# A change to a kernel

A Trainium2 kernel in raw Bass. Each change is traced through the code before it is run; then its result is given, and at the end why.

## The inputs

From the reference program:

~~~python
D_MODEL = 1024
BATCH = 1
SEQ = 1024
DEPTH = 1
HEAD_DIM = 64
N_ATT_HEADS = 6
N_KV_GROUPS = 2
ATT_WIDTH = N_ATT_HEADS * HEAD_DIM
KV_WIDTH = N_KV_GROUPS * HEAD_DIM
N_IDX_HEADS = 8
IDX_DIM = 32
TOPK_MAX = 256
Q_BLOCK = 128
CONV_CHANNELS = 384
SHORT_CONV_K = 3
N_CROSS_HEADS = 4
CROSS_WIDTH = N_CROSS_HEADS * HEAD_DIM
MEM_LEN = 256
N_BRANCHES = 3
D_FF = 2816
FFN_CONV_K = 3
ROPE_THETA = 500000.0
ROPE_FRACTION = 4
NORM_EPS = 1e-6
PROJ_SIZES = (ATT_WIDTH, KV_WIDTH, KV_WIDTH, N_IDX_HEADS * IDX_DIM, IDX_DIM, N_IDX_HEADS,
              3 * CONV_CHANNELS, CROSS_WIDTH, N_BRANCHES * D_MODEL)
PROJ_WIDTH = sum(PROJ_SIZES)
N_MIXERS = 2
N_MEM = 256
MEM_HEADS = 4
MEM_HD = 64
SB_HEADS = 12
SB_HD = 64
SB_BLOCK = 128
HG_HEADS = 6
HG_DK = 128
HG_DV = 128
HG_CHUNK = 64
D_FF_2 = 4 * D_MODEL
D_MIX = SB_HEADS * SB_HD + MEM_HEADS * MEM_HD
SB_PROJ = 3 * SB_HEADS * SB_HD + MEM_HEADS * MEM_HD
N_LAYERS_A = (DEPTH + N_MIXERS - 1) // N_MIXERS
LN_EPS = 1e-5
def setup_inputs(seed=0):
    out = dict(first_inputs(seed))
    for name, value in second_inputs(seed + 1).items():
        if name != "x":
            out[name + "_2"] = value
    return out
def setup_inputs(seed=0):
    import zlib
    import numpy as np
    out = dict(_drawn_inputs(seed))
    spreads = {}
    factors = {'b_gate': 8.0, 'g_mem': 8.0, 'g_ffn': 4.074, 'g_final': 2.702, 'ln_ffn_b_2': 2.782}
    for name, (base, spread) in spreads.items():
        noise = np.random.default_rng([zlib.crc32(name.encode()), seed]).standard_normal(out[name].shape)
        drawn = base * np.exp(spread * noise) if base else spread * noise
        out[name] = __import__('jax').numpy.asarray(drawn.astype(out[name].dtype))
    for name, factor in factors.items():
        out[name] = (out[name] * factor).astype(out[name].dtype)
    return out
~~~

## The kernel

This version passes the check below. Parts that the changes do not touch are left out, as marked.

~~~python
from contextlib import ExitStack
import numpy as np
import concourse.bass as bass
from concourse import mybir
F32 = mybir.dt.float32
F32R = mybir.dt.float32r
ACT = mybir.ActivationFunctionType
ALU = mybir.AluOpType
AX = mybir.AxisListType
P = 128
S = 1024
D = 1024
KB = D // P
TB = S // P
MEM = 256
HD = 64
ATT_H, GROUPS = 6, 2
IDX_H, IDX_D = 8, 32
TOPK = 256
# ... lines 20 to 26 left out
SCALE = HD ** -0.5
IDX_SCALE = (IDX_H * IDX_D) ** -0.5
NEG = -1e30
TAKEN = -3e38
# ... lines 31 to 42 left out
T_FF = T_WO + KB
FULL, REST = FB // FG, FB % FG
# ... lines 45 to 54 left out
FF_USES = 2 * FG + KB
U_KV2 = T_FF + FULL * FF_USES
# ... lines 57 to 63 left out
for _name, _n in (("g_mix", KB), ("g_mem", KB), ("g_ffn", KB), ("g_final", KB), ("ln1_g", KB),
                  ("ln1_b", KB), ("ln2_g", KB), ("ln2_b", KB), ("b_gate", 3 * KB), ("taps_short", 9),
                  ("pick_wi", IDX_H), ("taps_ff", 6 * FB)):
    SMALL[_name] = _at
# ... lines 68 to 75 stand in the diff
HEAD_STEPS = 12
PAIR_STEPS = 2 * HEAD_STEPS
STICK_STEPS = SB_H * HEAD_STEPS
TURN_LAG, PV_LAG = 6, 8
STRIPS = 7
# ... lines 81 to 87 left out
    for _n in range(24):
# ... lines 89 to 98 left out
def score_at(i):
    return P * (i * (i + 1) // 2)
# ... lines 101 to 104 left out
def build(nc, io, out):
    with ExitStack() as ctx:
        base = (nc.sbuf_base + 31) // 32 * 32
        def at(name, shape, dtype, kib):
            return nc.alloc_sbuf_tensor_at(name, shape, dtype, offset=base + int(kib * 1024))
        def sem(name):
            return ctx.enter_context(nc.semaphore(name))
        def pair(name):
            return [sem(f"{name}{s}") for s in range(2)]
# ... lines 114 to 118 left out
        T = at("T", [P, 4, S], F32, 88)
        mats = {name: at(name, [P, P], F32, 104 + 0.5 * n) for n, name in enumerate(MATRICES)}
        ident, ones = mats["ident"], mats["ones"]
# ... lines 122 to 125 left out
        Y0 = 112
        k_f = at("k_f", [P, S], F32, Y0)
        q_f = at("q_f", [P, 3, S], F32, Y0 + 4)
        v_f = at("v_f", [P, TB, P], F32, Y0 + 16)
        score = at("score", [P, score_at(TB)], F32, Y0 + 20)
# ... lines 131 to 145 left out
        qi_hi, qi_lo = (at(n, [P, 2, IDX_S], F32R, 88 + 6 * m) for m, n in enumerate(("qi_hi", "qi_lo")))
        ki_hi, ki_lo = (at(n, [P, S], F32R, Y0 + 98 + 4 * m) for m, n in enumerate(("ki_hi", "ki_lo")))
        stack_in = at("stack_in", [P, 4 * STACK], F32, Y0 + 36)
        stack_mats = at("stack_mats", [P, 4, STACK], F32R, Y0 + 106)
        ki_stack = at("ki_stack", [P, S], F32R, Y0 + 46)
        qi_stack = at("qi_stack", [P, IDX_H, IDX_S], F32R, Y0 + 50)
        yc_hi = at("yc_hi", [P, 3, S], F32R, Y0 + 74)
# ... lines 153 to 161 stand in the diff
        qc2_f = at("qc2_f", [P, 2, S], F32, Y0 + 38)
        y2_f = at("y2_f", [P, KB, S], F32, Y0 + 38)
        qs_hi, qs_lo, ks = (at(n, [P, 3, S], F32R, Y0 + 12 * m) for m, n in enumerate(("qs_hi", "qs_lo", "ks")))
# ... lines 165 to 169 left out
        out_low = at("out_low", [HD, 2, 512], F32, Y0 + 104)
        stay = [at(f"stay{n}", [P, 512], F32, kib) for n, kib in enumerate((96, 98, 100, 102, 107, Y0 + 36, Y0 + 108))]
# ... lines 172 to 175 left out
        row_max, neg_max = tiny[:, 0:8], tiny[:, 8:16]
        row_sum, inv_sum = tiny[:, 16:24], tiny[:, 24:32]
# ... lines 178 to 181 left out
        dense = ctx.enter_context(nc.psum_tensor("dense", [P, 2, S], F32))
        side = ctx.enter_context(nc.psum_tensor("side", [P, 2, S], F32))
        weights_loaded = [sem(f"weights_loaded{r}") for r in range(RAW)]
        weights_rounded, weights_split = sem("weights_rounded"), sem("weights_split")
        tile_done, first_done = sem("tile_done"), sem("first_of_two_done")
        sums_free = pair("sums_free")
        consts_in, tables_in, x_back, out_stored = sem("consts_in"), sem("tables_in"), sem("x_back"), sem("out_stored")
        x_loaded = [sem(f"x_loaded{c}") for c in range(4)]
        mem_loaded, mem2_loaded = sem("mem_loaded"), sem("mem2_loaded")
        met = {e: sem(f"met_{e}") for e in ("pe", "act", "dve")}
        squares, squares_used = sem("squares_ready"), sem("squares_used")
        sum_ready, own_ready = sem("sum_ready"), sem("own_sums_ready")
        std_ready, diag_ready, spread_ready = sem("std_ready"), sem("diagonals_ready"), sem("spread_ready")
        scaled, shifted = sem("scaled_ready"), sem("shifted_ready")
        centred = sem("centred_ready")
        parts = {n: (sem(n + "_rounded"), sem(n + "_split")) for n in (
            "h", "mem", "ym", "yc", "ya", "merged", "h2", "hidden", "x2", "mem2", "y2", "x3", "hidden2")}
        yc_ready = sem("conv_out_ready")
        turned, roped, turn_free = sem("proj_turned"), sem("proj_rotated"), pair("turn_free")
        idx_round, idx_split, stacked, stack_copied = (sem("index_rounded"), sem("index_split"), sem("index_stacked"),
                                                       sem("index_stack_copied"))
        idx_ready, rel_ready, rel_used = sem("index_products"), sem("relu_ready"), sem("relu_used")
# ... lines 204 to 209 stand in the diff
        att_sums, att_free, merged_sum = sem("att_out_ready"), pair("att_out_free"), sem("merged_ready")
        tap_ready, taps_done, acted = sem("first_tap_ready"), sem("taps_done"), sem("hidden_gate_ready")
        product_ready, squared = sem("hidden_product_ready"), sem("hidden_squared")
        v_copied, v_turned, v_rounded, v_split = (sem("stick_values_copied"), sem("stick_values_turned"),
                                                  sem("stick_values_rounded"), sem("stick_values_split"))
        half_done = sem("stick_half_done")
        q_rounded, q_split, k_rounded, k_split = (sem("stick_q_rounded"), sem("stick_q_split"), sem("stick_k_rounded"),
                                                  sem("stick_k_split"))
        z_ready, stay_ready, scanned, w_ready = (sem("z_ready"), sem("stay_ready"), sem("stay_scanned"),
                                                 sem("stick_weights_ready"))
        w_turned, w_round, w_split = sem("stick_weights_turned"), sem("stick_weights_rounded"), sem("stick_weights_split")
        pv_done, low_ready, y_copied = sem("stick_pv_done"), sem("stick_low_parts_ready"), sem("stick_heads_copied")
        x_spilled, x_returned = sem("x_spilled"), [sem(f"x_returned{n}") for n in range(2)]
        spill_gate = nc.dram_tensor("spill_gate", [KB, P, S], F32).ap()
# ... lines 224 to 229 stand in the diff
            return side[:, 0, 512 * (m % 2) + c0:512 * (m % 2) + 512]
        def z_bank(n):
            return side[:, 1, 512 * (n % 2):512 * (n % 2) + chunk(n)[5]]
        def project_bank(p, c, half):
            return dense[:, 1 if p == 0 and c == 1 else 0, 512 * half:512 * half + 512]
# ... lines 235 to 242 left out
        def meet(eng, me, count):
            count[0] += 1
            eng.drain().then_inc(met[me], 1)
            for other in met:
                if other != me:
                    eng.wait_ge(met[other], count[0])
# ... lines 249 to 273 left out
        def _(pool):
            def split(t, r, loads):
                pool.wait_ge(weights_loaded[r], loads)
                pool.tensor_tensor(w_hi[:, r % 2, :], raw[:, r, :], zero[:, 0:1].broadcast_to([P, D]), ALU.add).then_inc(weights_rounded, 1)
# ... lines 278 to 281 left out
            pool.drain()
# ... lines 283 to 298 left out
            def split_part(t, part):
# ... lines 300 to 311 left out
                done = pool.tensor_tensor(w_lo[:, t % 2, half], raw[:, t % RAW, half], w_hi[:, t % 2, half].bitcast(F32),
                                          ALU.subtract)
                if part == 3:
                    done.then_inc(weights_split, 1)
            def stick_steps():
                for n in range(STICK_STEPS):
                    w, width = weights_of(n), chunk(n)[5]
                    pool.wait_ge(scanned, n + 1)
                    pool.tensor_tensor(w[:, 0:width - 1], w[:, 0:width - 1], stay[n % STRIPS][:, 1:width], ALU.mult
                                       ).then_inc(w_ready, 1)
                    if n in SPLIT_W:
# ... lines 323 to 333 stand in the diff
                pool.tensor_tensor(w_lo[:, t % 2, :], raw[:, t % RAW, :], w_hi[:, t % 2, :].bitcast(F32), ALU.subtract
                                   ).then_inc(weights_split, 1)
            split_tiles(T_KV2 + 4, T_SB + 3)
# ... lines 337 to 339 left out
        def _(pe):
            met_n, norm_n = [0], {"sq": 0, "mean": 0, "diag": 0}
# ... lines 342 to 358 left out
            def tile(t, u, hi=a_hi, lo=a_lo, blocks=KB, width=S, at_block=0, ready=None, i=0, per=(0, 0),
# ... lines 360 to 364 left out
                product(t % 2, halves(dense, s, width), hi, lo, blocks, at_block, ready).then_inc(done, 1)
# ... lines 366 to 482 left out
            def probs_turn(n, n0, blocks):
                pe.wait_ge(lg_p, n0 + n + 1)
                if n >= 2:
                    pe.wait_ge(lg_oc, n0 + n - 1)
                for b in range(blocks):
                    last = pe.transpose(dense[:, n % 2, b * P:b * P + P], T[:, n % 2, b * P:b * P + P], ident[:, :])
                last.then_inc(lg_t, 1)
            def memory(u_kv, qc, n0):
                emptied(pe, u_kv + 2)
                emptied(pe, u_kv + 3)
                for mt in range(2):
                    for j in range(2):
                        last = pe.transpose(side[:, 0, mt * MEM + j * P:mt * MEM + j * P + P],
                                            vm_t[:, j, mt * P:mt * P + P], ident[:, :])
                last.then_inc(mturned, 1)
                meet(pe, "pe", met_n)
                for n in range(TB + 2):
                    if n < TB:
                        if n >= 2:
                            pe.wait_ge(lg_exp, n0 + n - 1)
                        for h in range(4):
                            o = 512 * (h % 2) + MEM * (h // 2)
                            r = slice(HD * (h % 2), HD * (h % 2) + HD)
                            last = pe.matmul(side[:, n % 2, o:o + MEM], qc[r, h // 2, n * P:n * P + P], km_f[r, h // 2, :],
                                             start=h < 2, stop=True, skip_group_check=True)
                        last.then_inc(lg_ready, 1)
                    if 1 <= n <= TB:
                        probs_turn(n - 1, n0, KB)
                    if n >= 2:
                        b = n - 2
                        pe.wait_ge(lg_tc, n0 + b + 1)
                        for h in range(4):
                            q = 2 * (h % 2) + h // 2
                            for mt in range(2):
                                last = pe.matmul(dense[:, b % 2, h * P:h * P + P], vm_f[:, mt, h // 2 * P:h // 2 * P + P],
                                                 T[:, 2 + b % 2, (2 * q + mt) * P:(2 * q + mt) * P + P],
                                                 start=h == 0 and mt == 0, stop=mt == 1, skip_group_check=True)
                        last.then_inc(lg_o, 1)
                meet(pe, "pe", met_n)
# ... lines 522 to 524 left out
            def gate_blocks(i):
                for j in range(2):
                    for c in range(4):
# ... lines 528 to 530 left out
                        else:
                            if isinstance(i, int) and j == 0:
                                pe.wait_ge(parts["yc"][1], 3)
                                pe.wait_ge(parts["ym"][1], 2)
                            tile(t, t, hi=yc_hi, lo=yc_lo, blocks=3, i=i, per=(8, 8), done=first_done)
                            if not isinstance(i, int):
                                pe.wait_ge(branch_free[j], i)
# ... lines 538 to 564 stand in the diff
                t = T_ATT + n
                tile(t, t, hi=ya_hi, lo=ya_lo, blocks=3, done=first_done)
                if n >= 2:
                    pe.wait_ge(att_free[n % 2], n // 2)
                product(t % 2, halves(side, n % 2), ya_hi, ya_lo, 3, at_block=3).then_inc(tile_done, 1)
            for n in range(KB):
                if n == 0:
                    two_tiles(T_WO, T_WO, parts["merged"][1], lag=4)
# ... lines 573 to 603 left out
            h2 = parts["h2"][1]
            hidden = parts["hidden"][1]
            repeat(pe, FULL, feed(T_FF, T_FF, 2 * FG, hidden, FG, (FF_TILES, FF_USES), h2, 0))
            for n in range(4):
                tile(T_KV2 + n, U_KV2 + n, hi=m_hi, lo=m_lo, width=MEM, ready=parts["mem2"][1] if n == 0 else None)
            feed(T_REST, U_REST, 2 * REST, hidden, REST, (0, 0), None, FULL * FG)(0, behind=squares_part)
            rms(S, begin=KB - 2)
# ... lines 611 to 617 stand in the diff
                    if half == 0:
                        pe.wait_ge(weights_split, t + 1)
                    if c == 0 and p:
                        pe.wait_ge(v_split, 2 * p - 1 + half)
# ... lines 622 to 625 left out
                o, x = project_bank(p, c, half), slice(512 * half, 512 * half + 512)
# ... lines 627 to 663 left out
            def values(u):
                head, kind, b = u // HEAD_STEPS, u % HEAD_STEPS // 4, 3 - u % 4
                c0, kb = P * b if kind < 2 else 0, b + 4 * (kind == 1)
                first = u % 4 == 0 and kind < 2
# ... lines 668 to 712 left out
        def _(act):
            met_n, norm_n = [0], {"used": 0, "own": 0, "scaled": 0}
# ... lines 715 to 755 left out
            def memory_copy(t, u, n, qc):
                act.wait_ge(tile_done, t + 1)
                dst, width = (km_f[:, n, :], MEM) if n < 2 else (vm_t[:, n - 2, :], MEM) if n < 4 else (qc[:, n - 4, :], S)
                act.activation(dst, dense[:, u % 2, 0:width], ACT.Copy).then_inc(sums_free[u % 2], 1)
            act.activation(ki_hi[:, :], ki_f[:, :], ACT.Copy).then_inc(idx_round, 1)
            for t in range(2):
                act.activation(qi_hi[:, t, :], qi_f[:, t, TOPK:S], ACT.Copy).then_inc(idx_round, 1)
            for n in range(IDX_H + 1):
                act.wait_ge(stacked, n + 1)
                act.activation(ki_stack[0:STACK, :] if n == 0 else qi_stack[0:STACK, n - 1, :],
                               side[0:STACK, n % 2, 0:S if n == 0 else IDX_S], ACT.Copy).then_inc(stack_copied, 1)
            for n in range(IDX_STEPS):
# ... lines 768 to 771 left out
                act.activation(T[:, n % 2, 0:P * (i + 1)], side[:, n % 2, 0:P * (i + 1)], ACT.Relu).then_inc(rel_ready, 1)
# ... lines 773 to 775 left out
            def memory(yf, y0, n0):
                meet(act, "act", met_n)
                for n in range(TB + 2):
                    if n < TB:
                        act.wait_ge(lg_max, n0 + n + 1)
                        if n >= 2:
                            act.wait_ge(lg_t, n0 + n - 1)
                        for q in range(4):
                            e = 4 * (n % 2) + q
                            last = act.activation(T[:, n % 2, q * MEM:q * MEM + MEM], side[:, n % 2, q * MEM:q * MEM + MEM],
                                                  ACT.Exp, bias=neg_max[:, e:e + 1], scale=SCALE,
                                                  accum_out=row_sum[:, e:e + 1])
                        last.then_inc(lg_exp, 1)
                    if 1 <= n <= TB:
                        copy_turned(n - 1, n0, S)
                    if n >= 2:
                        b = n - 2
                        act.wait_ge(lg_o, n0 + b + 1)
                        heads = dense[:, b % 2, 0:512].rearrange("p (j e q) -> p j e q", j=2, e=2)
                        for e in range(2):
                            r = slice(HD * e, HD * e + HD)
                            last = act.activation(yf[r, y0:y0 + 2, b * P:b * P + P], heads[r, :, e, :], ACT.Copy)
                        last.then_inc(lg_oc, 1)
            def copy_turned(n, n0, width):
                act.wait_ge(lg_t, n0 + n + 1)
                if n >= 2:
                    act.wait_ge(lg_o, n0 + n - 1)
                act.activation(T[:, 2 + n % 2, 0:width], dense[:, n % 2, 0:width], ACT.Copy).then_inc(lg_tc, 1)
            memory(ym_f, 0, 0)
            act.drain()
# ... lines 806 to 811 stand in the diff
                if j:
                    act.wait_ge(conv_used, j)
                act.activation(T[:, 0, :], dense[:, t % 2, :], ACT.Copy).then_inc(sums_free[t % 2], 1)
                act.wait_ge(yc_ready, j + 1)
                act.activation(yc_hi[:, j, :], T[:, 2, :], ACT.Copy).then_inc(parts["yc"][0], 1)
            def gate_blocks(i):
                first = isinstance(i, int)
                for j in range(2):
                    t = T_GATE + 4 * j
                    for c in range(3):
                        b = SMALL["b_gate"] + 3 * j + c
                        act.activation(bias_now[:, :], small[:, b:b + 1] if first else small[:, bass.ds(i * 6 + b, 1)], ACT.Copy)
                        act.drain()
# ... lines 825 to 832 left out
                        act.drain()
                        if c == 0:
                            act.dma_start(spill_gate[bass.ds(i * 2 + j, 1)].rearrange("a p s -> p (a s)")
                                          if not first else spill_gate[j], T[:, j, :]).then_inc(gate_spilled[j], 16)
                    act.wait_ge(part_ready, i * 2 + (j + 1))
                    act.dma_start(spill_part[bass.ds(i * 2 + j, 1)].rearrange("a p s -> p (a s)")
                                  if not first else spill_part[j], gates[:, 2 * j, :]).then_inc(part_spilled[j], 16)
# ... lines 840 to 843 left out
            meet(act, "act", met_n)
            def fetch(j):
                act.dma_start(back[:, 2 * (j % 2), :], spill_gate[j]).then_inc(fetched[j % 2], 16)
# ... lines 847 to 871 stand in the diff
                    fetch(j + 2)
                act.activation(a_hi[:, j, :], T[:, j % 2, :], ACT.Copy).then_inc(parts["merged"][0], 1)
                if j in (KB // 2 - 2, KB - 2):
                    half = slice(0, KB // 2) if j < KB // 2 else slice(KB // 2, KB)
# ... lines 876 to 880 left out
            act.activation(m_hi[:, :, :], m_in[:, :, :], ACT.Copy).then_inc(parts["mem2"][0], 1)
            def gated(i, t0, n_f, f0, per):
                cols = SMALL["taps_ff"] + 6 * f0
                act.drain()
                act.activation(taps_act[:, 0:6 * n_f], small[:, bass.ds(i * (6 * FG) + cols, 6 * n_f)]
                               if not isinstance(i, int) else small[:, cols:cols + 6 * n_f], ACT.Copy)
                act.drain()
                for f in range(n_f):
                    for c in range(2):
# ... lines 890 to 893 left out
                        if f >= 2 or not isinstance(i, int) or f0:
                            act.wait_ge(parts["hidden"][1] if c == 0 else product_ready, i * FG + (f0 + f - 1))
                        act.activation(T[:, slot, :], dense[:, u % 2, :], ACT.Copy,
                                       scale=taps_act[:, 6 * f + 3 * c + 2:6 * f + 3 * c + 3]).then_inc(tap_ready, 1)
# ... lines 898 to 900 left out
                    act.activation(b_hi[:, f, :], T[:, 2 * (f % 2), :], ACT.Copy).then_inc(parts["hidden"][0], 1)
            gu = [T_FF]
            repeat(act, FULL, lambda i: gated(i, T_FF, FG, 0, FF_TILES))
            for n in range(5):
                if n < 4:
# ... lines 906 to 909 left out
                    act.activation(w_hi[:, t % 2, :], raw[:, t % RAW, :], ACT.Copy).then_inc(weights_rounded, 1)
                if n:
                    memory_copy(T_KV2 + n - 1, U_KV2 + n - 1, n - 1, None)
# ... lines 913 to 915 left out
            root(TB, EPS_RMS)
            round_scaled(a_hi, lambda k: x_res[:, k, :], "x2")
            for n in range(2):
# ... lines 919 to 925 stand in the diff
                src, x = project_bank(p, 0, half), slice(512 * half, 512 * half + 512)
                if half:
                    act.wait_ge(tile_done, T_SB + 3 * p + 1)
                else:
                    act.wait_ge(half_done, 3 * p + 1)
                for e in range(2):
                    if 2 * p + e >= 3:
                        act.wait_ge(z_ready, HEAD_STEPS * (2 * p + e - 2))
                    for d in range(2):
                        last = act.activation(qs_hi[HD * d:HD * d + HD, (2 * p + e) % 3, x], src[HD * e:HD * e + HD, :], ACT.Copy,
                                              scale=SCALE)
# ... lines 937 to 947 left out
            def copy_values(p, half):
# ... lines 949 to 952 left out
                act.activation(sv_t[:, 512 * half:512 * half + 512], project_bank(p, 2, half), ACT.Copy).then_inc(v_copied, 1)
# ... lines 954 to 1021 left out
        def _(dve):
            met_n, norm_n = [0], {"sum": 0, "std": 0, "shift": 0}
# ... lines 1024 to 1085 left out
            dve.tensor_tensor(ki_lo[:, :], ki_f[:, :], ki_hi[:, :].bitcast(F32), ALU.subtract).then_inc(idx_split, 1)
# ... lines 1087 to 1091 left out
            for n in range(IDX_STEPS):
                i, h = TOPK // P + n // IDX_H, n % IDX_H
                w = P * (i + 1)
                sc = score[:, score_at(i):score_at(i) + w]
                dve.wait_ge(rel_ready, n + 1)
                if h == 0:
                    dve.tensor_scalar(sc, T[:, n % 2, 0:w], wi_f[:, i, h:h + 1], None, ALU.mult).then_inc(rel_used, 1)
                else:
                    dve.drain()
                    dve.scalar_tensor_tensor(sc, T[:, n % 2, 0:w], wi_f[:, i, h:h + 1], sc, ALU.mult, ALU.add
                                             ).then_inc(rel_used, 1)
            dve.drain()
# ... lines 1104 to 1106 left out
            dve.drain()
            def topk_round():
                for i in range(TOPK // P, TB):
                    dve.max(best[:, i - TOPK // P, :], score[:, score_at(i):score_at(i + 1)])
                dve.drain()
                for i in range(TOPK // P, TB):
                    sc = score[:, score_at(i):score_at(i + 1)]
                    dve.match_replace(sc, best[:, i - TOPK // P, :], sc, TAKEN)
                dve.drain()
            def memory(n0, layer):
                dve.wait_ge(mturned, layer + 1)
                dve.tensor_copy(vm_f[:, :, :], side[:, 0, 0:512].rearrange("p (m d) -> p m d", m=2))
                meet(dve, "dve", met_n)
                for n in range(TB):
                    e = 4 * (n % 2)
                    dve.wait_ge(lg_ready, n0 + n + 1)
                    dve.tensor_reduce(row_max[:, e:e + 4], side[:, n % 2, :].rearrange("p (q m) -> p q m", q=4), AX.X,
                                      ALU.max)
                    dve.drain()
                    dve.tensor_scalar(neg_max[:, e:e + 4], row_max[:, e:e + 4], -SCALE, None, ALU.mult
                                      ).then_inc(lg_max, 1)
                    dve.wait_ge(lg_exp, n0 + n + 1)
                    dve.reciprocal(inv_sum[:, e:e + 4], row_sum[:, e:e + 4])
                    dve.drain()
                    for q in range(4):
                        pq = T[:, n % 2, q * MEM:q * MEM + MEM]
                        last = dve.tensor_scalar(pq, pq, inv_sum[:, e + q:e + q + 1], None, ALU.mult)
                    last.then_inc(lg_p, 1)
            memory(0, 0)
# ... lines 1136 to 1141 stand in the diff
                    topk_round()
                emptied(dve, t)
                dve.wait_ge(tile_done, t + 2)
                dve.tensor_tensor(T[:, 1, :], dense[:, (t + 1) % 2, :], T[:, 0, :], ALU.mult
                                  ).then_inc(sums_free[(t + 1) % 2], 1)
                dve.drain().then_inc(conv_used, 1)
                dve.tensor_scalar(T[:, 2, :], T[:, 1, :], par("taps_short", 3 * j + 2), None, ALU.mult)
                for d in (1, 2):
                    dve.drain()
                    dve.scalar_tensor_tensor(T[:, 2, d:S], T[:, 1, 0:S - d], par("taps_short", 3 * j + 2 - d), T[:, 2, d:S],
                                             ALU.mult, ALU.add)
                dve.drain()
# ... lines 1154 to 1156 left out
                dve.drain().then_inc(yc_ready, 1)
                low((yc_hi[:, j, :], yc_lo[:, j, :]), j, T[:, 2, :], "yc", j + 1)
            def gate_blocks(i):
                for j in range(2):
# ... lines 1161 to 1166 left out
                    dve.wait_ge(first_done, i * 2 + (j + 1))
                    dve.tensor_tensor(g1, dense[:, (t + 3) % 2, :], g1, ALU.mult).then_inc(sums_free[(t + 3) % 2], 1)
                    dve.wait_ge(tile_done, i * 8 + (t + 4))
                    dve.tensor_tensor(g2, side[:, j, :], g2, ALU.mult).then_inc(branch_free[j], 1)
# ... lines 1171 to 1195 stand in the diff
                    t, m = T_ATT + j // 2, j // 2
                    src = dense[:, t % 2, :] if j % 2 == 0 else side[:, m % 2, :]
                    if j >= 2:
                        dve.wait_ge(parts["merged"][1], j - 1)
# ... lines 1200 to 1206 left out
                    dve.drain()
# ... lines 1208 to 1222 left out
            dve.wait_ge(parts["mem2"][0], 1)
            for k in range(KB):
                dve.tensor_tensor(m_lo[:, k, :], m_in[:, k, :], m_hi[:, k, :].bitcast(F32), ALU.subtract
                                  ).then_inc(parts["mem2"][1], 1)
# ... lines 1227 to 1235 left out
            def gated(i, t0, u0, n_f, f0, per, n0):
                cols = SMALL["taps_ff"] + 6 * f0
                dve.drain()
                dve.tensor_copy(taps_dve[:, 0:6 * n_f], small[:, bass.ds(i * (6 * FG) + cols, 6 * n_f)]
                                if not isinstance(i, int) else small[:, cols:cols + 6 * n_f])
                dve.drain()
                for f in range(n_f):
                    for c in range(2):
                        u, slot = u0 + 2 * f + c, 2 * (f % 2) + c
                        dve.wait_ge(tap_ready, i * (2 * FG) + (2 * (f0 + f) + c + 1))
                        for d in (1, 2):
# ... lines 1247 to 1249 left out
                            if d == 1:
                                dve.drain()
                        last.then_inc(sums_free[u % 2], 1)
                        dve.drain().then_inc(taps_done, 1)
                    g, v = T[:, 2 * (f % 2), :], T[:, 2 * (f % 2) + 1, :]
                    dve.wait_ge(acted, i * FG + (f0 + f + 1))
                    dve.tensor_tensor(g, g, v, ALU.mult).then_inc(product_ready, 1)
                    dve.wait_ge(parts["hidden"][0], i * FG + (f0 + f + 1))
                    dve.tensor_tensor(b_lo[:, f, :], g, b_hi[:, f, :].bitcast(F32), ALU.subtract
                                      ).then_inc(parts["hidden"][1], 1)
                down(i, t0 + 2 * n_f, u0 + 2 * n_f, per, n0)
            repeat(dve, FULL, lambda i: gated(i, T_FF, T_FF, FG, 0, FF_TILES, 12))
# ... lines 1262 to 1268 stand in the diff
            dve.drain()
            def take_q(p, half):
                src, x = project_bank(p, 0, half), slice(512 * half, 512 * half + 512)
                dve.wait_ge(q_rounded, 2 * p + half + 1)
                for e in range(2):
                    r, s = slice(HD * e, HD * e + HD), (2 * p + e) % 3
                    for d in range(2):
                        last = dve.scalar_tensor_tensor(qs_lo[HD * d:HD * d + HD, s, x], src[r, :], SCALE,
                                                        qs_hi[r, s, x].bitcast(F32), ALU.mult, ALU.subtract)
# ... lines 1278 to 1304 left out
            for n in range(STICK_STEPS + PV_LAG + 1):
                e = n - PV_LAG - 1
                if e >= 0 and group_end(e) is not None:
                    head, th = group_end(e) // 2, group_end(e) % 2
                    dve.wait_ge(low_ready, group_end(e) + 1)
                    dve.tensor_tensor(y2_f[HD * (head % 2):HD * (head % 2) + HD, head // 2, 512 * th:512 * th + 512],
                                      out_bank(th)[0:HD, :], out_low[:, th, :], ALU.add).then_inc(y_copied, 1)
                if n < STICK_STEPS:
                    _, kind, _, _, _, width = chunk(n)
                    strip, before = stay[n % STRIPS], stay[(n - 4) % STRIPS]
# ... lines 1315 to 1389 left out
        at = 0
# ... lines 1391 to 1471 left out
    for n, half in ((0, 4), (2, 8)):
# ... lines 1473 to 1512 left out
~~~

## The check

Each version is built for the chip and then run in the instruction-level simulator with its race detector on. The run must end, and the outputs must be finite and agree with the reference within bounds. A version can fail by a data race, a semaphore race, a deadlock, NaN or inf, wrong values, a read of memory that it has not written, or a refusal by the build. The simulator fills memory that was never written with NaN and refuses most reads of bytes that still belong to an earlier tile.

## Change 1, to the kernel above

~~~diff
--- before.py
+++ after.py
@@ -68,8 +68,17 @@
     _at += _n
 SMALL_N = _at
 IDX_STEPS = (TB - TOPK // P) * IDX_H
-DSA_PLAN = [(i, h) for i in range(TB) for h in range(ATT_H)]
+DSA_PLAN = [(i, g) for i in range(TB) for g in range(GROUPS)]
 DSA_STEPS = len(DSA_PLAN)
+REP = ATT_H // GROUPS
+DSA_TURNS = [(s, kb) for s, (i, g) in enumerate(DSA_PLAN) for kb in range(i + 1)]
+DSA_X0 = [DSA_TURNS.index((s, 0)) for s in range(DSA_STEPS)] + [len(DSA_TURNS)]
+DSA_LEAD, DSA_LAG, DSA_STRIPS = 2, 3, 9
+LOGITS_AT = {}
+for _n in range(REP * DSA_LEAD, REP * DSA_STEPS):
+    _s = _n // REP - DSA_LEAD
+    LOGITS_AT.setdefault(DSA_X0[_s] + (_n % REP) * (DSA_PLAN[_s][0] + 1) // REP, []).append(_n)
+DUP_AT = {DSA_X0[s]: s + DSA_LEAD + 1 for s in range(DSA_STEPS - DSA_LEAD - 1)}
 IDX_S = S - TOPK
 STACK = 3 * IDX_D
 MATRICES = ("ident", "ones", "swap_att", "swap_idx", "rep_ki", "rep_swap_ki", "causal_q", "strict_q")
@@ -153,9 +162,15 @@
         yc_lo = at("yc_lo", [P, 3, S], F32R, Y0 + 86)
         gates = at("gates", [P, 4, S], F32, Y0 + 38)
         ya_f = at("ya_f", [P, 3, S], F32, Y0 + 38)
-        ya_hi = at("ya_hi", [P, 3, S], F32R, Y0 + 50)
-        ya_lo = at("ya_lo", [P, 3, S], F32R, Y0 + 62)
-        back = at("back", [P, 4, S], F32, Y0 + 74)
+        ya_hi = at("ya_hi", [P, 3, S], F32R, Y0 + 58)
+        ya_lo = at("ya_lo", [P, 3, S], F32R, Y0 + 70)
+        back = at("back", [P, 4, S], F32, Y0 + 82)
+        k_stack = at("k_stack", [P, GROUPS, S], F32R, Y0 + 98)
+        v_stack = [at(f"v_stack{g}", [P, TB, P], F32R, Y0 + (54, 106)[g]) for g in range(GROUPS)]
+        strips = [at(f"strip{n}", [P, S], F32, 24 + 4 * n) for n in range(DSA_STRIPS)]
+        pt_hi, pt_lo = (at(n, [P, 4, REP * P], F32R, 60 + 6 * m) for m, n in enumerate(("pt_hi", "pt_lo")))
+        qd_hi, qd_lo = (at(n, [P, 3, REP, P], F32R, 72 + 4.5 * m) for m, n in enumerate(("qd_hi", "qd_lo")))
+        att_low = at("att_low", [HD, 2, REP * P], F32, 81)
         x_res = at("x_res", [P, KB, S], F32, Y0)
         b_hi = at("b_hi", [P, FG, S], F32R, Y0 + 38)
         b_lo = at("b_lo", [P, FG, S], F32R, Y0 + 54)
@@ -204,6 +219,12 @@
         mturned = sem("mem_values_turned")
         lg_ready, lg_max, lg_exp, lg_p = sem("logits_ready"), sem("row_max_ready"), sem("exp_ready"), sem("probs_ready")
         lg_t, lg_tc, lg_o, lg_oc = (sem("probs_turned"), sem("probs_copied"), sem("heads_ready"), sem("heads_copied"))
+        kv_round, kv_split, picked, masked = sem("kv_rounded"), sem("kv_split"), sem("keys_picked"), sem("masks_ready")
+        dup_round, dup_split = sem("queries_rounded"), sem("queries_split")
+        d_ready, d_max, d_exp, d_inv, d_probs = (sem("att_logits_ready"), sem("att_row_max_ready"), sem("att_exp_ready"),
+                                                 sem("att_inverse_ready"), sem("att_probs_ready"))
+        d_turned, d_round, d_split = sem("att_probs_turned"), sem("att_probs_rounded"), sem("att_probs_split")
+        d_out, d_low, d_copied = sem("att_values_done"), sem("att_low_parts_ready"), sem("att_heads_copied")
         conv_used = sem("conv_gate_used")
         part_ready, branch_free = sem("partial_ready"), pair("branch_free")
         gate_spilled, part_spilled, fetched = pair("gate_spilled"), pair("partial_spilled"), pair("fetched")
@@ -224,6 +245,12 @@
         spill_x = nc.dram_tensor("spill_x", [P, KB, S], F32).ap()
         spill_part = nc.dram_tensor("spill_part", [KB, P, S], F32).ap()
         block = ctx.enter_context(nc.Block())
+        def att_turn_bank(x):
+            return dense[:, 0, 512 * (x % 2):512 * (x % 2) + REP * P]
+        def att_out_bank(s):
+            return dense[:, 1, 512 * (s % 2):512 * (s % 2) + REP * P]
+        def group_rows(g):
+            return slice(HD * g, HD * g + HD)
         def out_bank(kind, c0=0):
             return dense[:, 1, 512 * (kind > 0) + c0:512 * (kind > 0) + 512]
         def turn_bank(m, c0=0):
@@ -323,11 +350,25 @@
                         t, part = SPLIT_W[n]
                         split_part(T_SB + t, part)
             split_tiles(RAW, T_ATT + 2)
-            for i in range(TB):
+            pool.wait_ge(picked, 1)
+            for i in range(TOPK // P, TB):
+                sc = score[:, score_at(i):score_at(i + 1)]
+                pool.tensor_scalar(sc, sc, TAKEN / 2, NEG, ALU.is_gt, ALU.mult).then_inc(masked, 1)
+            def att_low_part(i):
                 cols = slice(i * P, i * P + P)
                 pool.wait_ge(parts["ya"][0], i + 1)
                 pool.tensor_tensor(ya_lo[:, :, cols], ya_f[:, :, cols], ya_hi[:, :, cols].bitcast(F32), ALU.subtract
                                    ).then_inc(parts["ya"][1], 1)
+            for n in range(REP * DSA_STEPS):
+                s, e = n // REP, n % 8
+                w = P * (DSA_PLAN[s][0] + 1)
+                pool.wait_ge(d_inv, n + 1)
+                pool.tensor_scalar(strips[n % DSA_STRIPS][:, 0:w], strips[n % DSA_STRIPS][:, 0:w], inv_sum[:, e:e + 1], None,
+                                   ALU.mult).then_inc(d_probs, 1)
+                if n % (GROUPS * REP) == GROUPS * REP - 1 and s >= 2 * GROUPS:
+                    att_low_part(s // GROUPS - 2)
+            for i in range(TB - 2, TB):
+                att_low_part(i)
             split_tiles(T_ATT + 2, T_KV2)
             for t in range(T_KV2, T_KV2 + 4):
                 pool.wait_ge(weights_rounded, t + 1)
@@ -538,27 +579,46 @@
                             product(t % 2, halves(side, j), ym_hi, ym_lo, 2, at_block=3).then_inc(tile_done, 1)
             repeat(pe, 4, gate_blocks)
             meet(pe, "pe", met_n)
-            for n in range(DSA_STEPS + 2):
-                if n < DSA_STEPS:
-                    i, h = DSA_PLAN[n]
-                    r = slice(HD * (h // 3), HD * (h // 3) + HD)
-                    if n >= 2:
-                        pe.wait_ge(lg_max, TB + n - 1)
-                    for c in range(0, P * (i + 1), 512):
-                        e = min(P * (i + 1), c + 512)
-                        last = pe.matmul(side[:, n % 2, c:e], q_f[r, h % 3, i * P:i * P + P], k_f[r, c:e], start=True,
-                                         stop=True)
-                    last.then_inc(lg_ready, 1)
-                if 1 <= n <= DSA_STEPS:
-                    probs_turn(n - 1, TB, DSA_PLAN[n - 1][0] + 1)
+            pe.wait_ge(kv_split, 2 * GROUPS)
+            def att_logits(n):
+                s, j = n // REP, n % REP
+                i, g = DSA_PLAN[s]
+                pe.wait_ge(dup_split, s + 1)
                 if n >= 2:
-                    b = n - 2
-                    i = DSA_PLAN[b][0]
-                    pe.wait_ge(lg_tc, TB + b + 1)
-                    for kb in range(i + 1):
-                        last = pe.matmul(dense[:, b % 2, 0:P], v_f[:, kb, :], T[:, 2 + b % 2, kb * P:kb * P + P],
-                                         start=kb == 0, stop=kb == i)
-                    last.then_inc(lg_o, 1)
+                    pe.wait_ge(d_max, n - 1)
+                for c in range(0, P * (i + 1), 512):
+                    e = min(P * (i + 1), c + 512)
+                    pe.matmul(side[:, n % 2, c:e], qd_hi[:, s % 3, j, :], k_stack[:, g, c:e], start=True, stop=False)
+                    last = pe.matmul(side[:, n % 2, c:e], qd_lo[:, s % 3, j, :], k_stack[:, g, c:e], start=False, stop=True)
+                last.then_inc(d_ready, 1)
+            def att_turn(x):
+                s, kb = DSA_TURNS[x]
+                if kb == 0:
+                    pe.wait_ge(d_probs, REP * (s + 1))
+                if x >= 2:
+                    pe.wait_ge(d_split, x - 1)
+                for j in range(REP):
+                    last = pe.transpose(att_turn_bank(x)[:, j * P:j * P + P],
+                                        strips[(REP * s + j) % DSA_STRIPS][:, kb * P:kb * P + P], ident[:, :])
+                last.then_inc(d_turned, 1)
+            def att_values(x):
+                s, kb = DSA_TURNS[x]
+                i, g = DSA_PLAN[s]
+                if kb == 0 and s >= 2:
+                    pe.wait_ge(d_copied, s - 1)
+                pe.wait_ge(d_split, x + 1)
+                pe.matmul(att_out_bank(s), v_stack[g][:, kb, :], pt_hi[:, x % 4, :], start=kb == 0, stop=False)
+                pe.matmul(att_out_bank(s), v_stack[g][:, kb, :], pt_lo[:, x % 4, :], start=False, stop=kb == i
+                          ).then_inc(d_out, 1)
+            for n in range(REP * DSA_LEAD):
+                att_logits(n)
+            for x in range(len(DSA_TURNS) + DSA_LAG):
+                if x < len(DSA_TURNS):
+                    att_turn(x)
+                for n in LOGITS_AT.get(x, ()):
+                    att_logits(n)
+                if x >= DSA_LAG:
+                    att_values(x - DSA_LAG)
             meet(pe, "pe", met_n)
             pe.wait_ge(parts["ya"][1], TB)
             for n in range(KB // 2):
@@ -611,7 +671,7 @@
             two_tiles(T_MEM2, U_MEM2, parts["x2"][1])
             emptied(pe, U_MEM2)
             emptied(pe, U_MEM2 + 1)
-            memory(U_KV2, qc2_f, TB + DSA_STEPS)
+            memory(U_KV2, qc2_f, TB)
             def project(p, c, half, begin, end):
                 t = T_SB + 3 * p + c
                 if begin == 0:
@@ -806,6 +866,10 @@
             for k in range(2):
                 act.activation(ym_hi[:, k, :], ym_f[:, k, :], ACT.Copy).then_inc(parts["ym"][0], 1)
             meet(act, "act", met_n)
+            for g in range(GROUPS):
+                act.activation(k_stack[group_rows(g), g, :], k_f[group_rows(g), :], ACT.Copy).then_inc(kv_round, 1)
+            for g in range(GROUPS):
+                act.activation(v_stack[g][:, :, 0:HD], v_f[:, :, HD * g:HD * g + HD], ACT.Copy).then_inc(kv_round, 1)
             for j in range(3):
                 t = T_CONV + 3 * j
                 act.wait_ge(tile_done, t + 1)
@@ -847,25 +911,47 @@
                 act.dma_start(back[:, 2 * (j % 2) + 1, :], spill_part[j]).then_inc(fetched[j % 2], 16)
             fetch(0)
             fetch(1)
+            def att_high(i):
+                act.wait_ge(d_copied, GROUPS * (i + 1))
+                act.activation(ya_hi[:, :, i * P:i * P + P], ya_f[:, :, i * P:i * P + P], ACT.Copy).then_inc(parts["ya"][0], 1)
+            def round_queries(s):
+                i, g = DSA_PLAN[s]
+                if s >= 3:
+                    act.wait_ge(d_ready, REP * (s - 2))
+                for half in (g, 1 - g):
+                    last = act.activation(qd_hi[group_rows(half), s % 3, :, :], q_f[group_rows(g), :, i * P:i * P + P], ACT.Copy)
+                last.then_inc(dup_round, 1)
+            def exponentials(n):
+                w, e = P * (DSA_PLAN[n // REP][0] + 1), n % 8
+                act.wait_ge(d_max, n + 1)
+                act.activation(strips[n % DSA_STRIPS][:, 0:w], strips[n % DSA_STRIPS][:, 0:w], ACT.Exp, bias=neg_max[:, e:e + 1],
+                               scale=SCALE, accum_out=row_sum[:, e:e + 1]).then_inc(d_exp, 1)
+            for s in range(DSA_LEAD + 1):
+                round_queries(s)
+            for n in range(REP * DSA_LEAD):
+                exponentials(n)
+            for x in range(len(DSA_TURNS) + DSA_LAG + 1):
+                if x < len(DSA_TURNS):
+                    act.wait_ge(d_turned, x + 1)
+                    if x >= 4:
+                        act.wait_ge(d_out, x - 3)
+                    act.activation(pt_hi[:, x % 4, :], att_turn_bank(x), ACT.Copy).then_inc(d_round, 1)
+                for n in LOGITS_AT.get(x - 1, ()):
+                    exponentials(n)
+                if x in DUP_AT:
+                    round_queries(DUP_AT[x])
+                e = x - DSA_LAG - 1
+                if e >= 0 and e + 1 in DSA_X0:
+                    s = DSA_X0.index(e + 1) - 1
+                    act.wait_ge(d_out, e + 1)
+                    if s >= 2:
+                        act.wait_ge(d_copied, s - 1)
+                    act.activation(att_low[:, s % 2, :], att_out_bank(s)[HD:P, :], ACT.Copy).then_inc(d_low, 1)
+                    if s % GROUPS == 1 and s > 1:
+                        att_high(s // GROUPS - 1)
+            att_high(TB - 1)
+            meet(act, "act", met_n)
             act.dma_start(m_in[:, :, :], io["mem2_t"]).then_inc(mem2_loaded, 16)
-            for n in range(DSA_STEPS + 2):
-                if n < DSA_STEPS:
-                    w, e = P * (DSA_PLAN[n][0] + 1), n % 8
-                    act.wait_ge(lg_max, TB + n + 1)
-                    act.activation(T[:, n % 2, 0:w], T[:, n % 2, 0:w], ACT.Exp, bias=neg_max[:, e:e + 1], scale=SCALE,
-                                   accum_out=row_sum[:, e:e + 1]).then_inc(lg_exp, 1)
-                if 1 <= n <= DSA_STEPS:
-                    copy_turned(n - 1, TB, P * (DSA_PLAN[n - 1][0] + 1))
-                if n >= 2:
-                    i, h = DSA_PLAN[n - 2]
-                    r = slice(HD * (h // 3), HD * (h // 3) + HD)
-                    act.wait_ge(lg_o, TB + n - 1)
-                    act.activation(ya_f[r, h % 3, i * P:i * P + P], dense[r, n % 2, 0:P], ACT.Copy).then_inc(lg_oc, 1)
-                    if h == ATT_H - 1:
-                        act.wait_ge(lg_oc, TB + n - 1)
-                        act.activation(ya_hi[:, :, i * P:i * P + P], ya_f[:, :, i * P:i * P + P], ACT.Copy
-                                       ).then_inc(parts["ya"][0], 1)
-            meet(act, "act", met_n)
             for j in range(KB):
                 act.wait_ge(merged_sum, j + 1)
                 if j + 2 < KB:
@@ -919,7 +1005,7 @@
                 memory_copy(T_MEM2 + n, U_MEM2 + n, 4 + n, qc2_f)
             act.wait_ge(parts["x2"][1], KB)
             act.dma_start(spill_x, x_res[:, :, :]).then_inc(x_spilled, 16)
-            memory(y2_f, 6, TB + DSA_STEPS)
+            memory(y2_f, 6, TB)
             act.wait_ge(x_spilled, 16)
             meet(act, "act", met_n)
             def take_q(p, half):
@@ -1136,6 +1222,14 @@
             for k in range(2):
                 low((ym_hi[:, k, :], ym_lo[:, k, :]), k, ym_f[:, k, :], "ym", k + 1)
             meet(dve, "dve", met_n)
+            for g in range(GROUPS):
+                dve.wait_ge(kv_round, g + 1)
+                dve.tensor_tensor(k_stack[group_rows(1 - g), g, :], k_f[group_rows(g), :],
+                                  k_stack[group_rows(g), g, :].bitcast(F32), ALU.subtract).then_inc(kv_split, 1)
+            for g in range(GROUPS):
+                dve.wait_ge(kv_round, GROUPS + g + 1)
+                dve.tensor_tensor(v_stack[g][:, :, HD:P], v_f[:, :, HD * g:HD * g + HD], v_stack[g][:, :, 0:HD].bitcast(F32),
+                                  ALU.subtract).then_inc(kv_split, 1)
             for j in range(3):
                 t = T_CONV + 3 * j
                 with dve.Fori(0, 3 if j == 2 else 2):
@@ -1171,25 +1265,61 @@
                     dve.drain()
                     dve.tensor_tensor(g1, g1, g2, ALU.add).then_inc(part_ready, 1)
             repeat(dve, 4, gate_blocks)
-            sc = score[:, score_at(2):score_at(TB)]
-            dve.tensor_scalar(sc, sc, TAKEN / 2, NEG, ALU.is_gt, ALU.mult)
+            dve.drain().then_inc(picked, 1)
             meet(dve, "dve", met_n)
-            for n in range(DSA_STEPS):
-                i, e = DSA_PLAN[n][0], n % 8
+            def split_queries(s):
+                i, g = DSA_PLAN[s]
+                dve.wait_ge(dup_round, s + 1)
+                for half in (g, 1 - g):
+                    last = dve.tensor_tensor(qd_lo[group_rows(half), s % 3, :, :], q_f[group_rows(g), :, i * P:i * P + P],
+                                             qd_hi[group_rows(g), s % 3, :, :].bitcast(F32), ALU.subtract)
+                last.then_inc(dup_split, 1)
+            def mask(n):
+                s, e = n // REP, n % 8
+                i = DSA_PLAN[s][0]
                 w = P * (i + 1)
-                dve.wait_ge(lg_ready, TB + n + 1)
-                if n >= 2:
-                    dve.wait_ge(lg_t, TB + n - 1)
-                dve.tensor_tensor_reduce(out=T[:, n % 2, 0:w], in0=side[:, n % 2, 0:w],
+                dve.wait_ge(d_ready, n + 1)
+                if i >= TOPK // P:
+                    dve.wait_ge(masked, i - TOPK // P + 1)
+                if s >= 3:
+                    dve.wait_ge(d_turned, DSA_X0[s - 2])
+                dve.tensor_tensor_reduce(out=strips[n % DSA_STRIPS][:, 0:w], in0=side[:, n % 2, 0:w],
                                          in1=score[:, score_at(i):score_at(i) + w], scale=1.0, scalar=TAKEN, op0=ALU.add,
                                          op1=ALU.max, accum_out=row_max[:, e:e + 1])
                 dve.drain()
-                dve.tensor_scalar(neg_max[:, e:e + 1], row_max[:, e:e + 1], -SCALE, None, ALU.mult).then_inc(lg_max, 1)
-                dve.wait_ge(lg_exp, TB + n + 1)
-                dve.reciprocal(inv_sum[:, e:e + 1], row_sum[:, e:e + 1])
-                dve.drain()
-                dve.tensor_scalar(T[:, n % 2, 0:w], T[:, n % 2, 0:w], inv_sum[:, e:e + 1], None, ALU.mult
-                                  ).then_inc(lg_p, 1)
+                dve.tensor_scalar(neg_max[:, e:e + 1], row_max[:, e:e + 1], -SCALE, None, ALU.mult).then_inc(d_max, 1)
+            def inverse(n):
+                e = n % 8
+                dve.wait_ge(d_exp, n + 1)
+                if n >= 8:
+                    dve.wait_ge(d_probs, n - 7)
+                dve.reciprocal(inv_sum[:, e:e + 1], row_sum[:, e:e + 1]).then_inc(d_inv, 1)
+            for s in range(DSA_LEAD + 1):
+                split_queries(s)
+            for n in range(REP * DSA_LEAD + 2):
+                if n < REP * DSA_LEAD:
+                    mask(n)
+                if n >= 2:
+                    inverse(n - 2)
+            for x in range(len(DSA_TURNS) + DSA_LAG + 1):
+                if x < len(DSA_TURNS):
+                    dve.wait_ge(d_round, x + 1)
+                    dve.tensor_tensor(pt_lo[:, x % 4, :], att_turn_bank(x), pt_hi[:, x % 4, :].bitcast(F32), ALU.subtract
+                                      ).then_inc(d_split, 1)
+                for n in LOGITS_AT.get(x, ()):
+                    mask(n)
+                for n in LOGITS_AT.get(x - 2, ()):
+                    inverse(n)
+                if x in DUP_AT:
+                    split_queries(DUP_AT[x])
+                e = x - DSA_LAG - 1
+                if e >= 0 and e + 1 in DSA_X0:
+                    s = DSA_X0.index(e + 1) - 1
+                    i, g = DSA_PLAN[s]
+                    dve.wait_ge(d_low, s + 1)
+                    dve.tensor_tensor(ya_f[group_rows(g), :, i * P:i * P + P],
+                                      att_out_bank(s)[0:HD, :].rearrange("p (j q) -> p j q", j=REP),
+                                      att_low[:, s % 2, :].rearrange("p (j q) -> p j q", j=REP), ALU.add).then_inc(d_copied, 1)
             meet(dve, "dve", met_n)
             for j in range(KB + 1):
                 if j < KB:
@@ -1262,7 +1392,7 @@
             gated(0, T_REST, U_REST, REST, FULL * FG, 0, 12 + FULL * KB // 2)
             inverse_std(TB)
             scale_all(lambda k: x_res[:, k, :], lambda k: x_res[:, k, :], "g_final", "x2", a_hi, a_lo, S)
-            memory(TB + DSA_STEPS, 1)
+            memory(TB, 1)
             meet(dve, "dve", met_n)
             for n, name in enumerate(("ident", "strict_q")):
                 dve.tensor_copy(stick_mats[:, n, :], mats[name][:, :])
~~~

### Trace

1. The diff, hunk by hunk.
   - Constants: `DSA_PLAN` goes from 48 (block, head) steps to 16 (block, group) steps. `DSA_TURNS`, `DSA_X0`, `LOGITS_AT` and `DUP_AT` are new, with lead 2, lag 3 and 9 strips.
   - SBUF: `ya_hi`, `ya_lo` and `back` move. `k_stack`, `v_stack`, `strips`, `pt_*`, `qd_*` and `att_low` are new.
   - Semaphores: `kv_*`, `picked`, `masked`, `dup_*` and `d_*` are added.
   - PSUM: `att_turn_bank` is `dense[:,0]`, `att_out_bank` is `dense[:,1]`, and logits stay in `side`.
   - Pool: the score mask, the scaling of probabilities by `inv_sum`, and `ya_lo`.
   - PE: `att_logits`, `att_turn` and `att_values` replace the old loop.
   - The second memory call takes n0 `TB` on PE, ACT and DVE.
   - ACT and DVE: stacks of k and v before the convolutions, then the new attention loops. The `mem2_t` load moves after the meet.

2. Space and placement. Strips occupy 24 to 60 KiB, `pt_hi` 60 to 66, `pt_lo` 66 to 72, `qd_hi` 72 to 76.5, `qd_lo` 76.5 to 81 and `att_low` 81 to 84, all below `T` at 88. From `Y0`: `ya_f` 38 to 50, `v_stack0` 54 to 58, `ya_hi` 58 to 70, `ya_lo` 70 to 82, `back` 82 to 98, `k_stack` 98 to 106, `v_stack1` 106 to 110. The top equals that of the strip `stay` at `Y0 + 108`, which is 2 KiB long. The new buffers do not overlap one another. The addresses of `ym_*`, `best` and `a_*` are in left-out lines, so overlap with those stays open.

3. Operands. `k_stack` holds k rounded in rows of group g and the remainder in the other 64 rows; `qd_hi` and `qd_lo` repeat the query in both halves, so two matmuls give the whole product. `split_queries` reads `q_f[group_rows(g)...]` and `qd_hi[group_rows(g)...]`, both starting in the same quadrant. The Trainium skill's VectorE page warns about two SBUF inputs starting in different quadrants; that does not occur here. `mask`, the `pt_lo` subtraction and the `ya_f` addition each take one PSUM input and one SBUF input, within the one-PSUM-input limit of the skill's PSUM page. Each matmul output is at most 512 fp32 columns, one bank.

4. The schedule tables by hand. `DSA_PLAN` begins (0,0), (0,1), (1,0), (1,1), (2,0). A step has i+1 turns, so turn 0 is (s=0, kb=0), turn 1 is (1,0), turn 2 is (2,0), turn 3 is (2,1). `DSA_X0` begins 0, 1, 2, 4, 6, 9. For n=6, 7, 8, `_s` is 0 and the key is 0 + (0, 1, 2)*1//3 = 0, so `LOGITS_AT[0]` is [6, 7, 8]. For n=9, 10, 11 the key is 1. For n=12, 13 it is 2, and for n=14 it is 3.

5. Slot reuse in the middle. `mask(n)` with s>=3 waits `d_turned` >= `DSA_X0[s - 2]`, which covers all turns of s-3, the earlier owner of those three strips. `pt_hi` slot x%4 is rewritten after `d_out` >= x-3, so values x-4 are finished. `att_turn(x)` waits `d_split` >= x-1, which covers bank x%2's last reader. Statistic slot e=n%8: `mask(14)` is at x=3 and `inverse(6)` at x=2, so row sums are read before reuse. `inverse` waits `d_probs` >= n-7 before overwriting `inv_sum`. These close.

6. Is the first step's data available? The DVE prologue runs n=0 to 7: `mask` 0 to 5, and `inverse(n - 2)` 0 to 5. So `d_inv` reaches 6, the Pool loop multiplies strips 0 to 5, and `d_probs` reaches 6. `att_turn(0)` waits `d_probs` >= 3 and `att_turn(1)` waits 6; both pass.

7. Turn 2 opens step s=2 with kb=0. PE runs `pe.wait_ge(d_probs, REP * (s + 1))`, that is 9. Who raises `d_probs` to 9? Only the Pool loop increments it, at n=8 after `pool.wait_ge(d_inv, n + 1)`, that is 9. `d_inv` is incremented only in `inverse`, so `inverse(6)`, `inverse(7)` and `inverse(8)` must run.

8. Where does DVE call those? `for n in LOGITS_AT.get(x - 2, ()): inverse(n)` reaches key 0 at x=2. At x=0 and x=1 the keys are -2 and -1, which are absent. In iteration x=2 the first instruction is `dve.wait_ge(d_round, x + 1)`, that is 3, ahead of the inverses.

9. Can `d_round` reach 3 without turn 2? ACT at x=2 runs `act.wait_ge(d_turned, x + 1)`, that is 3, before the copy carrying the increment. `d_turned` is incremented once per `att_turn`, so 3 needs turn 2, which PE is holding at the wait for `d_probs` of 9. The chain is PE turn 2, Pool n=6 to 8, DVE `inverse(6..8)`, DVE wait on `d_round` 3, ACT round of x=2, PE turn 2. Every link is a blocking wait in program order, so it is a closed cycle.

10. Could the needed exponentials be the slack? ACT runs `exponentials(6..8)` at x=1 from key 0, so `d_exp` does reach 9, but DVE does not get to its wait on it. PE's `att_values` for x=0 comes only at iteration 3, so nothing there advances turn 2 either. No earlier DVE or ACT line supplies the missing inverses.

11. Other places, briefly. The second `memory` with n0 = `TB` matches, since the new attention no longer increments any `lg_` semaphore. The `masked` count is six, with a wait of at most 6. `kv_split` totals four, and PE waits for 4.

12. Weighing. The cycle of steps 7 to 9 is fixed by the tables and program order, so it holds on any schedule. Possible overlaps with buffers in left-out lines are only unknowns. The forecast is a stop in the attention loop at turn 2, with PE, Pool, DVE and ACT waiting on one another.

Verdict before the run: it deadlocks (chance of passing: 3 in 100).

### Result

The version deadlocked.

~~~text
DeadlockException: Deadlock detected!
simulate(): machine quiescent with 31 timeline(s) still parked — deadlock:
  core 0 I-11714: parked on SemWait { wait: SyncWait { sync_type: semaphore, id: 189, ant_name: Some("att_probs_turned"), wait_mode: sem_ge_imm, wait_value: Some(3), wait_reg: None }, receive_overhead_ns: 8 }
  core 0 I-14857: parked on SemWait { wait: SyncWait { sync_type: semaphore, id: 190, ant_name: Some("att_probs_rounded"), wait_mode: sem_ge_imm, wait_value: Some(3), wait_reg: None }, receive_overhead_ns: 7 }
[cut]
~~~

## Trying a fix

Steps 7 to 9 of the trace found this cycle. The parked waits for 3 on `att_probs_turned` and `att_probs_rounded` are `d_turned` in ACT and `d_round` in DVE at x=2; the rest is cut. `inverse(6)` to `inverse(8)` must precede that DVE wait.

~~~diff
--- before.py
+++ after.py
@@ -1309,5 +1309,5 @@
                 for n in LOGITS_AT.get(x, ()):
                     mask(n)
-                for n in LOGITS_AT.get(x - 2, ()):
+                for n in LOGITS_AT.get(x - 1, ()):
                     inverse(n)
                 if x in DUP_AT:
~~~

At x=1 DVE now waits only for `d_round` of 2, and ACT supplies `d_exp` of 9 in its own x=1. For every later step, the last key plus 1 lies below `DSA_X0[s]`, so all inverses precede the turn needing them. `mask(14)` at x=3 still follows `inverse(6)`, and the wait on `d_probs` remains. Counts and space are unchanged. The remaining risk is a fault later in the attention or an overlap with left-out buffers, hidden by the early stop. Chance of passing: 84 in 100.

The patched version passed the check.

The pass confirms the cycle and its cure: `inverse(6)` to `inverse(8)` now precede the wait that held them. One correction: at x=1 DVE does not wait "only for `d_round` of 2", because `mask(9)` to `mask(11)` and their `d_ready` waits also come first; PE serves these before turn 2. The edit moves every inverse of the turn loop one turn earlier, although only `inverse(6)` to `inverse(8)` had to move: for every later step the last key plus 2 already lay below `DSA_X0[s]`. The patched version was not run on a chip.

## Why change 1 failed

The rule that decides the case is the blocking wait in program order: a wait holds back everything after it on its engine, including increments on which that wait itself depends. Before the change, DVE ran the mask, the reciprocal and the scaling of one step in a row, so no inverse stood behind a wait for a later turn.

A chip would hang too: the cycle consists of ordinary semaphore waits, and the Trainium skill's page on hangs lists an unsatisfiable set of waits as a cause.

The trace in hindsight. Steps 7 to 9 decided the case, and they hold. Step 10 holds as well: the exponentials are not what is missing. Step 2 left overlap with buffers in left-out lines open; the deadlock itself does not settle that. The patched version keeps every placement of the change and passes the check, so no fault that the checker reports lies there. The trace named no second fault, and the run showed none.

To carry over. When a loop is software-pipelined over several engines, take the first turn of each step beyond the prologue, starting with the first such step, and check that every producer call it needs stands, in each engine's program order, ahead of any wait of that engine that this turn must satisfy.
